# A change to a kernel

A Trainium2 kernel in raw Bass. Each change is traced through the code before it is run; then its result is given, and at the end why.

## The inputs

From the reference program:

~~~python
D_MODEL = 1024
BATCH = 1
SEQ = 1024
DEPTH = 2
DEC_BATCH = 8
DEC_SEQ = 1
PAST_LEN = 1024
PAGE_SIZE = 128
MIX_W = D_MODEL
POOL_W = MIX_W // 2
POOL_WINDOWS = (2, 4, 8, 16)
POOL_GROUPS = len(POOL_WINDOWS)
POOL_GC = POOL_W // POOL_GROUPS
POOL_HIST = max(POOL_WINDOWS) - 1
ATTN_W = MIX_W - POOL_W
HEAD_DIM = 64
VDIM = 2 * HEAD_DIM
N_HEADS = ATTN_W // VDIM
IN_W = POOL_W + 3 * ATTN_W
D_FF = 2816
CONV_W = 3
ROPE_THETA = 10000.0
Q_BLOCK = 128
EPS = 1e-6
kernel_name = "hymba_pool_diffattn_convffn_step"
F32 = jnp.float32
_drawn_inputs = setup_inputs
def setup_inputs(seed: int = 0) -> dict:
    key = jax.random.key(seed)
    ks = jax.random.split(key, 24)
    n = lambda i, shape: jax.random.normal(ks[i], shape, F32)
    n_pages = PAST_LEN // PAGE_SIZE
    n_used = DEC_BATCH * n_pages
    n_pool = n_used + max(1, n_used // 4)
    page_table = jax.random.permutation(ks[0], n_pool)[:n_used].reshape(DEC_BATCH, n_pages).astype(jnp.int32)
    return {
        "x_prompt": n(1, (BATCH, SEQ, D_MODEL)),
        "x_sample": n(2, (DEC_BATCH, DEC_SEQ, D_MODEL)),
        "cache_k": n(3, (DEPTH, n_pool, PAGE_SIZE, N_HEADS, VDIM)),
        "cache_v": n(4, (DEPTH, n_pool, PAGE_SIZE, N_HEADS, VDIM)),
        "state_pool": n(5, (DEPTH, DEC_BATCH, POOL_HIST, POOL_W)),
        "state_conv": n(6, (DEPTH, DEC_BATCH, CONV_W - 1, D_FF)),
        "page_table": page_table,
        "norm1_g": 1.0 + 0.02 * n(7, (DEPTH, D_MODEL)),
        "w_in": n(8, (DEPTH, D_MODEL, IN_W)) * D_MODEL ** -0.5,
        "pool_w": n(9, (DEPTH, POOL_GROUPS, POOL_GC, POOL_GC)) * POOL_GC ** -0.5,
        "pool_scale": 1.0 + 0.1 * n(10, (DEPTH, POOL_W)),
        "lam_q1": 0.1 * n(11, (DEPTH, HEAD_DIM)),
        "lam_k1": 0.1 * n(12, (DEPTH, HEAD_DIM)),
        "lam_q2": 0.1 * n(13, (DEPTH, HEAD_DIM)),
        "lam_k2": 0.1 * n(14, (DEPTH, HEAD_DIM)),
        "subln_g": 1.0 + 0.02 * n(15, (DEPTH, VDIM)),
        "w_out": n(16, (DEPTH, MIX_W, D_MODEL)) * MIX_W ** -0.5,
        "norm2_g": 1.0 + 0.02 * n(17, (DEPTH, D_MODEL)),
        "w_up": n(18, (DEPTH, D_MODEL, 2 * D_FF)) * D_MODEL ** -0.5,
        "conv_w": n(19, (DEPTH, CONV_W, D_FF)) * CONV_W ** -0.5,
        "conv_b": 0.01 * n(20, (DEPTH, D_FF)),
        "w_down": n(21, (DEPTH, D_FF, D_MODEL)) * D_FF ** -0.5,
        "final_g": 1.0 + 0.02 * n(22, (D_MODEL,)),
    }
def setup_inputs(seed=0):
    import zlib
    import numpy as np
    out = dict(_drawn_inputs(seed))
    spreads = {}
    factors = {'subln_g': 4.849, 'conv_b': 21.941, 'final_g': 8.065, 'norm2_g': 2.806}
    for name, (base, spread) in spreads.items():
        noise = np.random.default_rng([zlib.crc32(name.encode()), seed]).standard_normal(out[name].shape)
        drawn = base * np.exp(spread * noise) if base else spread * noise
        out[name] = __import__('jax').numpy.asarray(drawn.astype(out[name].dtype))
    for name, factor in factors.items():
        out[name] = (out[name] * factor).astype(out[name].dtype)
    return out
~~~

## The kernel

This version passes the check below. Parts that the changes do not touch are left out, as marked.

~~~python
import math
from contextlib import ExitStack
import numpy as np
import concourse.bass as bass
from concourse import mybir
F32 = mybir.dt.float32
F32R = mybir.dt.float32r
I32 = mybir.dt.int32
BF16 = mybir.dt.bfloat16
ALU = mybir.AluOpType
ACT = mybir.ActivationFunctionType
AX_X = mybir.AxisListType.X
P = 128
D_MODEL, SEQ, DEPTH, DEC_BATCH = 1024, 1024, 2, 8
PAST_LEN, PAGE_SIZE = 1024, 128
N_PAGES = PAST_LEN // PAGE_SIZE
RUN = 8
# ... lines 18 to 20 left out
N_HEADS, HEAD_DIM = 4, 64
# ... lines 22 to 26 left out
T = SEQ + DEC_BATCH
NT = 3
TW = T // NT
KC = D_MODEL // P
FC = D_FF // P
QT_N = SEQ // P
# ... lines 33 to 37 left out
U_K, U_Q, U_V = (lambda h: 4 + 3 * h), (lambda h: 5 + 3 * h), (lambda h: 6 + 3 * h)
U_O, U_Z, U_FFN = 16, 24, 25
U_LAYER = U_FFN + 3 * FC
CHUNKS, RAW_CHUNKS, CHUNK_AT = 6, 3, 18
# ... lines 42 to 75 left out
def constants():
# ... lines 77 to 83 left out
    put("rowsel", np.tile(np.eye(8), (2, 1)), slice(0, 16))
# ... lines 85 to 97 left out
    half = HEAD_DIM // 2
# ... lines 99 to 106 left out
def hybrid_decoder_kernel(nc, x_prompt, x_sample, cache_k, cache_v, state_pool, state_conv, page_table, w_in, pool_w,
# ... lines 108 to 110 left out
    with ExitStack() as ctx:
        SBUF_AT = [16512]
        def sb(name, shape, dt=F32):
            width = 2 if dt == BF16 else 4
            at = SBUF_AT[0]
            SBUF_AT[0] += -(-math.prod(shape[1:]) * width // 32) * 32
            return nc.alloc_sbuf_tensor_at(name, shape, dt, offset=at)
        def over(name, shape, at, dt=F32):
            return nc.alloc_sbuf_tensor_at(name, shape, dt, offset=at)
        def sem(name):
            return ctx.enter_context(nc.semaphore(name))
# ... lines 122 to 127 left out
        w_lo = sb("w_lo", [P, SLOTS, 1024], F32R)
        CON_AT = SBUF_AT[0]
        con = sb("con", [P, CON_W])
        par = sb("par", [P, DEPTH, P])
        mask = sb("mask", [P, 2, P], BF16)
        stat = sb("stat", [P, 2, 8])
        small = sb("small", [P, 48])
        nrs = sb("nrs", [P, QT_N + 1])
# ... lines 136 to 142 stand in the diff
        lam = sb("lam", [P, 16])
        pages = sb("pages", [P, DEC_BATCH], I32)
        idx = sb("idx", [P, DEPTH * N_HEADS, DEC_BATCH], I32)
        ARENA_AT = SBUF_AT[0]
        arena = sb("arena", [P, 15360])
        assert SBUF_AT[0] <= 229368, SBUF_AT[0]
        def area(at, width):
            return arena[:, at:at + width]
# ... lines 151 to 167 stand in the diff
        sq_buf = (area(9280, PAIRS * 2 * TW), area(12032, PAIRS * 2 * TW))
        pool_b = area(1032, 1167)
        u_ext = (area(4263, 1167), area(5430, 1167))
        pool_a = area(6597, 1167)
        hist = area(7764, 480).rearrange("p (h b j) -> p h b j", h=N_HEADS, b=8)
        pw = area(9280 + 4 * T, 512)
        pool_d = [area(9280 + T * h, T) for h in range(N_HEADS)]
        y_st = [area(2199, T)] + pool_d[:3]
# ... lines 176 to 187 left out
        bank = ctx.enter_context(nc.psum_tensor("bank", [P, 8, 512], F32))
        table_in, rope_in, params_in, lam_in_s, pages_in = (sem("table_in"), sem("rope_in"), sem("params_in"),
                                                            sem("lam_landed"), sem("pages_in"))
        x_in = [sem(f"x_in{i}") for i in range(QT_N + 1)]
        raw_in = [sem(f"raw_landed{i}") for i in range(SLOTS)]
        page_in = [sem(f"page_landed{i}") for i in range(4)]
        pw_in, st_in, sc_in, rot_in = (sem("pool_w_landed"), sem("state_pool_landed"), sem("state_conv_landed"),
                                       sem("rotated_landed"))
        k_out_s, v_out_s, ks_out_s, vs_out_s, u_out_s = (sem("k_stored"), sem("v_stored"), sem("k_sample_stored"),
                                                         sem("v_sample_stored"), sem("u_stored"))
        conv_out_s, pool_copy, y_out = sem("conv_stored"), sem("pool_copied"), sem("y_stored")
        y_spilled, o_spilled = sem("y_spilled"), [sem("o0_spilled"), sem("o1_spilled")]
        bank_full = [sem(f"bank{b}_full") for b in range(8)]
        bank_free = [sem(f"bank{b}_free") for b in range(8)]
        fg_full, fg_free = [sem("ffn0_full"), sem("ffn1_full")], [sem("ffn0_free"), sem("ffn1_free")]
        w_hi_done, w_lo_done = sem("w_hi_done"), sem("w_lo_done")
        chunk_hi, chunk_lo = sem("chunk_hi_done"), sem("chunk_lo_done")
        chunk_in = [sem(f"chunk{c}_landed") for c in range(RAW_CHUNKS, CHUNKS)]
        sq_done, sum_done, hi_done, lo_done = sem("sq_done"), sem("square_sums"), sem("act_hi_done"), sem("act_lo_done")
        norm_rs, norm_diag = sem("norm_rs"), sem("norm_diag")
        d_done, y_sent, roped, qk_done = (sem("pool_d_done"), sem("y_done"), sem("roped"), sem("self_scores"))
        q_spilled, q_spread = sem("q_spilled"), sem("q_spread")
        k_mul, k_red = sem("k_multiplied"), sem("k_reduced")
# ... lines 211 to 217 stand in the diff
                                                        sem("gate_lo_done"))
        dve_step, act_step, lam_sum, lam_exp = sem("dve_step"), sem("act_step"), sem("lam_sum"), sem("lam_exp")
        y_done, acc_done = sem("y_scaled"), sem("acc_done")
        def c_(name, rows=slice(None)):
            a, w = CON[name]
            return con[rows, a:a + w]
# ... lines 224 to 226 left out
        def sl(n, width):
# ... lines 228 to 231 left out
        ident, ones = c_("ident"), c_("ones")
        cos, sin = c_("cos"), c_("sin")
        def cols(t):
            return slice(t * TW, (t + 1) * TW)
        def tile_of(i):
            return cols(T_ORDER[i])
        def block_of(n):
            return (SEQ, DEC_BATCH) if n == QT_N else (ORDER[n] * P, P)
# ... lines 240 to 247 stand in the diff
                return 2 * QT_N - 1 - n
            return n
        USES, USE = [0] * 8, {}
        def claim(pe, name, b):
            USE[name] = (b, USES[b])
            if USES[b]:
                pe.wait_ge(bank_free[b], USES[b])
            USES[b] += 1
            return b
# ... lines 257 to 259 left out
        def full(eng, name):
            b, n = USE[name]
            eng.wait_ge(bank_full[b], n + 1)
            return b
        def freed(eng, name):
            b, n = USE[name]
            eng.wait_ge(bank_free[b], n + 1)
# ... lines 267 to 307 left out
                assert n < U_FFN + 2
                f_full(eng, ffn_use(l, 0, n - U_FFN - 1))
# ... lines 310 to 316 stand in the diff
        spill = nc.dram_tensor("mix_spill", [CHUNKS, P, T], F32).ap()
        q_rows = nc.dram_tensor("q_rows", [DEC_BATCH, P], F32).ap()
# ... lines 319 to 322 left out
        def _(pe):
# ... lines 324 to 328 left out
            for t in range(QT_N + 1):
# ... lines 330 to 335 left out
                ins.then_inc(bank_full[b], 1)
            def sums(ni, i):
# ... lines 338 to 342 left out
                ins.then_inc(bank_full[b], 1)
            def spread(ni, i):
                b = claim(pe, ("spread", ni, i), 7)
                pe.wait_ge(norm_diag, (ni * NT + i) * 2 + 2)
                pe.matmul(bank[:, b, 0:TW], ones, rb[:, tile_of(i)], start=True, stop=True).then_inc(bank_full[b], 1)
# ... lines 348 to 427 left out
            def scores(it, s):
# ... lines 429 to 443 left out
                for c, (b, rows) in enumerate(halves):
                    pe.matmul(last[c], mask[:, 0, :], mask[:, 1, :], start=False, stop=True
                              ).then_inc(bank_full[b], 1)
            def turn_p(it, s, r):
# ... lines 448 to 452 left out
                ins.then_inc(bank_full[b], 1)
            def weigh(it, s):
# ... lines 455 to 463 left out
                ins.then_inc(bank_full[b], 1)
            def turn_out(it, n):
                b = claim(pe, ("to", it, n), 6)
                if n == QT_N:
                    freed(pe, ("so", it))
                    pe.transpose(bank[:, b, 0:8], o_norm8, ident[0:8, 0:8]).then_inc(bank_full[b], 1)
                else:
                    freed(pe, ("o", it, n))
                    pe.transpose(bank[:, b, 0:P], o_norm, ident).then_inc(bank_full[b], 1)
            def turn_v(it, r, b):
                claim(pe, ("vt", it, r), b)
                l, h = it // N_HEADS, it % N_HEADS
                if r == 0:
                    freed(pe, ("g", l, U_V(h), NT - 1))
                for a in range(4):
                    i = 4 * r + a
                    ins = pe.transpose(bank[:, b, a * P:(a + 1) * P], v_T[:, i * P:(i + 1) * P], ident)
# ... lines 481 to 505 stand in the diff
                    freed(pe, ("sw", it))
                for j in range(4):
# ... lines 508 to 515 stand in the diff
                claim(pe, ("so", it), b)
                sel = c_("partsel")
                freed(pe, ("sv", it, 1))
# ... lines 519 to 524 stand in the diff
                    b = claim(pe, ("z", l, i, j), (1, 4)[j % 2])
                    if i == 0 and j == 0:
                        idle(pe, 2)
                        unit_ready(l, U_Z)
                    for a in range(2):
                        m = 2 * j + a
                        for n_, (w, x) in enumerate(((w_hi, act_hi), (w_lo, act_hi), (w_hi, act_lo))):
                            ins = pe.matmul(bank[:, b + a, 0:TW], w_of(w, l, U_Z, m), x[:, KC - 1, tile_of(i)],
                                            start=(n_ == 0), stop=(n_ == 2))
                    ins.then_inc(bank_full[b], 1)
            for l in range(DEPTH):
# ... lines 536 to 540 left out
                ins.then_inc(bank_full[b], 1)
# ... lines 542 to 567 left out
                ins.then_inc(bank_full[b], 1)
# ... lines 569 to 571 left out
                ins.then_inc(bank_full[b], 1)
# ... lines 573 to 576 left out
                pe.matmul(bank[0:16, b, QT_N:QT_N + 1], rb16[:, :], ident[:, 0:1], start=True, stop=True
                          ).then_inc(bank_full[b], 1)
# ... lines 579 to 588 left out
                for h in range(N_HEADS):
                    it = l * N_HEADS + h
                    final = h == N_HEADS - 1
# ... lines 592 to 597 left out
                    for s in range(QT_N):
# ... lines 599 to 601 left out
                        elif not final:
                            scores(it + 1, 0)
                        turn_p(it, s, 0)
                        if s == 7 and not final:
                            small_q(it + 1)
                        take(fill, part)
# ... lines 608 to 613 stand in the diff
                            turn_out(it - 1, QT_N - 1)
                        if s == 0:
                            turn_v(it, 0, 7)
                            turn_v(it, 1, 6)
                            small_v(it)
# ... lines 619 to 627 stand in the diff
                        if s == 7 and not final:
                            small_k(it + 1)
                        if final and s == 0:
                            weigh(it, s)
# ... lines 632 to 637 stand in the diff
                            sample_out(it, next(banks))
                        if not (final and s == 0):
                            weigh(it, s)
# ... lines 641 to 673 left out
                def state_rows(c):
                    pe.wait_ge(sc_in, (l * FC + c + 1) * 16)
                    pe.wait_ge(bank_free[6], T6_FFN[l] + c)
                    pe.matmul(bank[:, 6, 0:16], conv_st[:, :], ident[0:16, 0:16], start=True, stop=True
                              ).then_inc(bank_full[6], 1)
                def new_rows(c):
                    pe.wait_ge(taps0, l * FC + c + 1)
                    pe.wait_ge(bank_free[7], T7_FFN[l] + c)
                    pe.transpose(bank[0:26, 7, 0:P], ext_tail, ident).then_inc(bank_full[7], 1)
# ... lines 683 to 750 left out
        def _(sp):
# ... lines 752 to 779 left out
            def load_chunk(l, c):
# ... lines 781 to 789 left out
                else:
# ... lines 791 to 798 left out
                    sp.dma_start(chunk_buf(l, c), spill[c]).then_inc(chunk_in[c - RAW_CHUNKS], 16)
            def rotate(it, n):
# ... lines 801 to 813 left out
                for a in range(4):
                    to = 32 * (a ^ 1)
                    sp.dma_start(rot[to:to + 32, :], src[32 * a:32 * a + 32, :]).then_inc(rot_in, 16)
            def store_k(it):
                l, h = it // N_HEADS, it % N_HEADS
                for r in range(2):
                    freed(sp, ("kt", it, r))
                sp.dma_start(k_new_prompt[l, 0, :, :, h, :].rearrange("t p d -> p t d"), k_tok).then_inc(k_out_s, 16)
            def spread_q(it):
                l, h = it // N_HEADS, it % N_HEADS
                freed(sp, ("qs", it))
                if it:
# ... lines 826 to 832 stand in the diff
                sp.wait_ge(q_spilled, 16 * (it + 1))
                sp.dma_start(bq[:, 0:1024], q_rows.rearrange("b d -> (b d)").rearrange("(a n) -> a n", a=1)
                             .broadcast_to([P, 1024])).then_inc(q_spread, 16)
            def store_small_k(it):
                l, h = it // N_HEADS, it % N_HEADS
                freed(sp, ("ks", it))
                sp.dma_start(k_new_sample[l, :, 0, h, :], ks_out).then_inc(ks_out_s, 16)
            def store_v(it):
# ... lines 841 to 845 left out
                sp.dma_start(v_new_sample[l, :, 0, h, :], v_dup[0:8, :]).then_inc(vs_out_s, 16)
# ... lines 847 to 850 left out
            def spill_out(it):
                for m in range(QT_N + 1):
                    freed(sp, ("to", it, m))
                sp.dma_start(spill[N_HEADS + it % N_HEADS], q_buf[it % 2]).then_inc(o_spilled[it % N_HEADS], 16)
# ... lines 855 to 963 left out
        def _(pool):
# ... lines 965 to 983 left out
            def rms(it, n):
                pool.wait_ge(att_sq, it * (QT_N + 1) + turn_of(it, n) + 1)
                if n == QT_N:
                    ss, eps = ss8, c_("eps", slice(0, 8))
                else:
                    pool.wait_ge(eps_done, it * QT_N + n + 1)
                    ss, eps = stat[:, n % 2, 6:7], stat[:, n % 2, 3:4]
# ... lines 991 to 1014 left out
            for l in range(DEPTH):
# ... lines 1016 to 1031 left out
                for h in range(N_HEADS):
                    it = l * N_HEADS + h
                    final = h == N_HEADS - 1
# ... lines 1035 to 1095 left out
        def _(act):
            class Steps:
# ... lines 1098 to 1103 left out
                def then(self, ins):
                    act.wait_ge(act_step, self(ins))
# ... lines 1106 to 1117 left out
            def norm(ni, gains, added):
# ... lines 1119 to 1131 left out
                def take_sums(i):
# ... lines 1133 to 1137 left out
                    act.activation(nrs[0:rows, at + 2:at + 3], bank[0:rows, b, 2:3], ACT.Identity,
                                   bias=c_("eps_d", slice(0, rows))).then_inc(bank_free[b], 1)
                def take_rb(i):
                    b = full(act, ("spread", ni, i))
                    act.activation(rb[:, tile_of(i)], bank[:, b, 0:TW], ACT.Copy).then_inc(bank_free[b], 1)
# ... lines 1143 to 1157 left out
            act.dma_start(lam_in[:, :, :].rearrange("p n x -> p (n x)"),
                          lambdas.broadcast_to([P, 4 * DEPTH * HEAD_DIM])).then_inc(lam_in_s, 16)
            act.dma_start(pages[:, :], page_table).then_inc(pages_in, 16)
            def raw(it, name, n, t, dst):
                l = it // N_HEADS
                b = full(act, ("g", l, n, t))
                act.activation(dst[:, cols(t)], bank[:, b, 0:TW], ACT.Copy).then_inc(bank_free[b], 1)
# ... lines 1165 to 1167 left out
            def take_q(it, t):
# ... lines 1169 to 1172 left out
                    act.wait_ge(o_spilled[h - 2], 16 * (l + 1))
                raw(it, "q", U_Q(h), t, q_buf[it % 2])
            def take_v(it, t):
# ... lines 1176 to 1184 stand in the diff
                for r in range(2):
                    b = full(act, ("kt", it, r))
                    if r == 0 and h == 0:
                        act.wait_ge(d_done, (l + 1) * N_HEADS)
                    act.activation(k_tok[:, 4 * r:4 * r + 4, :], bank[:, b, :].rearrange("p (a b) -> p a b", a=4), ACT.Copy
                                   ).then_inc(bank_free[b], 1)
            def take_small_k(it):
# ... lines 1192 to 1195 left out
                act.activation(ks_out, bank[0:8, b, 0:P], ACT.Copy).then_inc(bank_free[b], 1)
            def take_small_v(it):
                l, h = it // N_HEADS, it % N_HEADS
# ... lines 1199 to 1205 stand in the diff
                if it:
                    act.wait_ge(q_spilled, 16 * it)
                act.activation(q_out, bank[0:8, b, 0:P], ACT.Copy).then_inc(bank_free[b], 1)
            def exps(it, s):
# ... lines 1210 to 1213 left out
                act.activation(probs[s % 2][:, 0:width], flat(b0)[:, 0:width], ACT.Exp, bias=st[:, 0:1], scale=-1.0,
                               accum_out=st[:, 4:5]).then_inc(bank_free[b0], 1)
                act.wait_ge(att_bias, it * 2 * QT_N + 2 * s + 2)
                act.activation(flat(b1)[:, 0:width], flat(b1)[:, 0:width], ACT.Exp, bias=st[:, 1:2], scale=-1.0,
                               accum_out=st[:, 5:6]).then_inc(exp1_done, 1)
            def square(it, n):
                if n == QT_N:
                    b = full(act, ("so", it))
                    act.activation(rows_out[0:8, :], bank[0:8, b, 0:P], ACT.Square, accum_out=ss8).then_inc(att_sq, 1)
# ... lines 1223 to 1226 left out
            def take_p(it, s, r):
                n = P * len(rounds(ORDER[s])[r])
                b = full(act, ("p", it, s, r))
                act.activation(a_T[:, r, 0:n], bank[:, b, 0:n], ACT.Copy).then_inc(bank_free[b], 1)
            def take_out(it, n):
# ... lines 1232 to 1235 left out
                if h == N_HEADS - 1:
                    act.activation(act_hi[:, KC - 1, at:at + width], bank[:, b, 0:width], ACT.Copy, scale=gain
                                   ).then_inc(mix_hi_done, 1)
# ... lines 1239 to 1256 stand in the diff
            def chunk_high(l, c):
                if c == 0:
                    unit_used(act, l, U_V(N_HEADS - 1))
                if c < RAW_CHUNKS:
                    landed(act, raw_chunk(l, c))
                elif c < CHUNKS:
                    act.wait_ge(chunk_in[c - RAW_CHUNKS], 16 * (l + 1))
# ... lines 1264 to 1266 left out
                act.activation(act_hi[:, c, :], chunk_buf(l, c), ACT.Copy).then_inc(chunk_hi, 1)
# ... lines 1268 to 1272 left out
            def take_u_rows(l):
                b = full(act, ("ut", l))
                freed(act, ("state", l))
                act.activation(u_rows[0:POOL_HIST, :], bank[0:POOL_HIST, b, :], ACT.Copy).then_inc(bank_free[b], 1)
                b = full(act, ("us", l))
                act.activation(u_rows[32:40, :], bank[0:8, b, :], ACT.Copy).then_inc(bank_free[b], 1)
            for l in range(DEPTH):
# ... lines 1280 to 1296 left out
                if l == 0:
                    act.wait_ge(lam_sum, 1)
                    act.activation(lam[:, 4:8], lam[:, 0:4], ACT.Exp).then_inc(lam_exp, 1)
# ... lines 1300 to 1326 left out
                for h in range(N_HEADS):
                    it = l * N_HEADS + h
# ... lines 1329 to 1334 stand in the diff
                            square(it - 1, QT_N - 1)
                            square(it - 1, QT_N)
                        take_p(it, s, 0)
                        if s == 7 and not final:
                            take_small_q(it + 1)
                        if s + 1 < QT_N or not final:
# ... lines 1341 to 1353 left out
                        if s == 0:
                            take_small_v(it)
                            if h:
                                take_out(it - 1, QT_N)
                            if final:
# ... lines 1359 to 1369 stand in the diff
                        if s == 7 and not final:
                            take_small_k(it + 1)
                        if final:
# ... lines 1373 to 1402 left out
                def conv(c, u):
                    f_freed(act, u)
                    act.activation(conv_c, ext[:, 2:1050], ACT.Identity, bias=p_at("conv_b", l, c),
                                   scale=p_at("conv_w", l, c + 2 * FC)).then_inc(taps0, 1)
                def silu(c):
# ... lines 1408 to 1411 left out
                    act.activation(gate[:, SEQ:T], conv_c[:, 1026:1048:3], ACT.Silu).then_inc(silu_done, 1)
                def store_conv(c):
                    act.wait_ge(bank_full[7], T7_FFN[l] + c + 1)
                    if not (isinstance(c, int) and l * FC + c == 0):
                        act.wait_ge(conv_out_s, (l * FC + c) * 48)
                    act.activation(conv_out, bank[0:26, 7, 0:P], ACT.Copy).then_inc(bank_free[7], 1)
                    act.wait_ge(bank_free[7], T7_FFN[l] + c + 1)
                    act.dma_start(conv_new_prompt[l, 0, :, sl(c * P, P)], conv_out[0:2, :]).then_inc(conv_out_s, 16)
# ... lines 1420 to 1444 left out
            for i in range(NT):
# ... lines 1446 to 1452 left out
                for k in range(KC):
                    act.activation(resid[:, k, tile_of(i)], resid[:, k, tile_of(i)], ACT.Copy,
                                   scale=p_at("final_g", 0, k)).then_inc(y_done, 1)
# ... lines 1456 to 1458 left out
            for i in range(NT):
# ... lines 1460 to 1462 left out
                act.activation(nrs[0:rows, at + 2:at + 3], bank[0:rows, b, 2:3], ACT.Identity,
                               bias=c_("eps_d", slice(0, rows))).then_inc(bank_free[b], 1)
# ... lines 1465 to 1476 left out
        def _(dve):
            class Steps:
# ... lines 1479 to 1484 left out
                def then(self, ins):
                    dve.wait_ge(dve_step, self(ins))
# ... lines 1487 to 1543 left out
            def norm(ni, gains, add_pair):
# ... lines 1545 to 1551 left out
                def tree(i):
                    dve.wait_ge(sq_done, (ni * NT + i + 1) * PAIRS)
                    sq = sq_buf[i % 2]
                    for width in (PAIRS * TW, 2 * TW, TW):
                        ins = dve.tensor_tensor(sq[:, 0:width], sq[:, 0:width], sq[:, width:2 * width], ALU.add)
# ... lines 1557 to 1678 left out
            def combine(it, s):
# ... lines 1680 to 1688 left out
                dve.scalar_tensor_tensor(out=pr, in0=flat(b)[:, 0:width], scalar=st[:, 7:8], in1=pr, op0=ALU.mult,
                                         op1=ALU.add).then_inc(bank_free[b], 1)
                dve.tensor_scalar(st[:, 3:4], st[:, 4:5], VDIM * EPS, st[:, 4:5], ALU.mult, ALU.mult
                                  ).then_inc(eps_done, 1)
            def normalise(it, n):
                dve.wait_ge(att_rms, it * (QT_N + 1) + turn_of(it, n) + 1)
                if n == QT_N:
                    b = USE["so", it][0]
                    dve.tensor_scalar(o_norm8, bank[0:8, b, 0:P], ss8, None, ALU.mult).then_inc(bank_free[b], 1)
# ... lines 1698 to 1701 left out
            def mix_low(l, n):
# ... lines 1703 to 1705 left out
                dve.scalar_tensor_tensor(out=act_lo[:, KC - 1, at:at + width], in0=bank[:, b, 0:width],
                                         scalar=p_at("subln_g", l, 0),
                                         in1=act_hi[:, KC - 1, at:at + width].bitcast(F32),
                                         op0=ALU.mult, op1=ALU.subtract).then_inc(bank_free[b], 1)
            def k_sum(it, b):
                dve.wait_ge(k_mul, it * DEC_BATCH + b + 1)
                src = page[:, b % 4, :, :].rearrange("p j (c d) -> p j c d", c=2)
                dve.tensor_reduce(s_score[:, :, b, :].rearrange("p c j -> p j c"), src, AX_X, ALU.add
                                  ).then_inc(k_red, 1)
            def take_v(it, r):
# ... lines 1716 to 1718 left out
                    if it % N_HEADS == 0:
                        dve.wait_ge(u_out_s, 32 * (it // N_HEADS + 1))
                b = full(dve, ("vt", it, r))
# ... lines 1722 to 1737 stand in the diff
                rows = resid[:, m, cols(t)]
                dve.tensor_tensor(rows, bank[:, b, 0:TW], rows, ALU.add).then_inc(bank_free[b], 1)
            def chunk_low(l, c):
                dve.wait_ge(chunk_hi, l * (CHUNKS + 1) + c + 1)
                dve.tensor_tensor(act_lo[:, c, :], chunk_buf(l, c), act_hi[:, c, :].bitcast(F32), ALU.subtract
                                  ).then_inc(chunk_lo, 1)
            for l in range(DEPTH):
                def add_down(i, j):
                    if l:
# ... lines 1747 to 1749 left out
                        dve.tensor_tensor(rows, grp(u[0])[:, 0:2, :], rows, ALU.add).then_inc(fg_free[u[0]], 1)
# ... lines 1751 to 1762 left out
                for h in range(N_HEADS):
                    it = l * N_HEADS + h
                    final = h == N_HEADS - 1
                    for s in range(QT_N):
                        after = (it, s + 1) if s + 1 < QT_N else (it + 1, 0)
                        follows = s + 1 < QT_N or not final
# ... lines 1769 to 1775 stand in the diff
                            normalise(it - 1, QT_N - 1)
                            normalise(it - 1, QT_N)
                        if s == 6 and not final:
# ... lines 1779 to 1782 left out
                            take_v(it, 0)
                            take_v(it, 1)
                        if final and s >= 1:
                            for n in slices_in(s, FILL_OUT, SLICE_OUT, 0):
                                add_out(l, n)
                            mix_low(l, s - 1)
                        if final and s == 0:
                            for c in range(CHUNKS + 1):
                                chunk_low(l, c)
# ... lines 1792 to 1800 stand in the diff
                        elif s == 6:
                            rope_q_sum(it + 1)
# ... lines 1803 to 1808 left out
                def add_z(i, j):
# ... lines 1810 to 1813 left out
                    dve.tensor_tensor(rows, bank[:, b:b + 2, 0:TW], rows, ALU.add).then_inc(bank_free[b], 1)
                for _ in norm(2 * l + 1, lambda k: p_at("norm2_g", l, k), add_z):
                    pass
                def take_a(c, u):
                    rows = ext[:, 1026:1050].rearrange("p (b j) -> p b j", b=8)
                    dve.wait_ge(bank_full[6], T6_FFN[l] + c + 1)
# ... lines 1820 to 1830 left out
                def taps(c):
                    dve.wait_ge(taps0, l * FC + c + 1)
                    dve.scalar_tensor_tensor(out=conv_c, in0=ext[:, 1:1049], scalar=p_at("conv_w", l, c + FC),
                                             in1=conv_c, op0=ALU.mult, op1=ALU.add).then_inc(tap1, 1)
                    dve.wait_ge(tap1, l * FC + c + 1)
                    dve.scalar_tensor_tensor(out=conv_c, in0=ext[:, 0:1048], scalar=p_at("conv_w", l, c),
                                             in1=conv_c, op0=ALU.mult, op1=ALU.add).then_inc(conv_done, 1)
# ... lines 1838 to 1843 left out
                def low_gate(c, hi, lo):
                    dve.wait_ge(g_hi_done, l * FC + c + 1)
                    dve.tensor_tensor(lo[:, :], gate, hi[:, :].bitcast(F32), ALU.subtract).then_inc(g_lo_done, 1)
# ... lines 1847 to 1878 left out
            def last_tree(i):
                dve.wait_ge(sq_done, (ni * NT + i + 1) * PAIRS)
                sq = sq_buf[i % 2]
                for width in (PAIRS * TW, 2 * TW, TW):
                    ins = dve.tensor_tensor(sq[:, 0:width], sq[:, 0:width], sq[:, width:2 * width], ALU.add)
# ... lines 1884 to 1944 left out
~~~

## The check

Each version is built for the chip and then run in the instruction-level simulator with its race detector on. The run must end, and the outputs must be finite and agree with the reference within bounds. A version can fail by a data race, a semaphore race, a deadlock, NaN or inf, wrong values, a read of memory that it has not written, or a refusal by the build. The simulator fills memory that was never written with NaN and refuses most reads of bytes that still belong to an earlier tile.

## Change 1, to the kernel above

~~~diff
--- before.py
+++ after.py
@@ -136,7 +136,7 @@
         rsv = sb("rsv", [P, QT_N + 1])
         rb16 = sb("rb16", [P, 16])
         rows_out = sb("rows_out", [P, P])
-        v_dup = sb("v_dup", [16, P])
+        v_dup = sb("v_dup", [8, P])
         conv_st = sb("conv_st", [16, P])
         parts_b = sb("parts_b", [P, P])
         utail = sb("utail", [P, 4, 23])
@@ -151,17 +151,19 @@
         q_buf = (area(1032, T), area(2064, T))
         k_buf = (area(0, T), area(3096, T))
         rot = area(4128, T)
-        v_T = area(5160, 1040)
+        v_T = area(5160, T)
         k_tok = area(5160, 1024).rearrange("p (a b) -> p a b", a=QT_N)
         v_tok = area(6200, 1024).rearrange("p (a b) -> p a b", a=QT_N)
         a_T = area(7224, 1024).rearrange("p (a b) -> p a b", a=2)
         bq = area(8248, T)
-        soft = bq[0:16, 0:1025]
+        soft = bq[:, 0:144].rearrange("p (c b j) -> p c b j", c=2, b=8)
+        soft_min, soft_sum, soft_row = bq[:, 144:160], bq[:, 160:176], bq[0:16, 176:177]
+        soft_diag, soft_own = bq[0:16, 184:200], bq[:, 280:296]
+        wts = bq[:, 200:272].rearrange("p (j b) -> p j b", j=RUN + 1)
         probs = (area(9280, 1024), area(10304, 512))
         page = area(10816, 4096).rearrange("p (s t d) -> p s t d", s=4, t=RUN)
         o_norm, o_norm8 = area(14912, P), area(15040, P)[0:8]
         junk = area(15168, P)
-        wts = area(15296, 64)
         parts_a = con[:, CON["causal"][0]:CON["causal"][0] + P]
         s_score = parts_b[:, :].rearrange("p (c b j) -> p c b j", c=2, b=8)
         rb = area(8248, T)
@@ -211,7 +213,9 @@
         att_bias, exp1_done, eps_done, att_sq, att_rms = (sem("att_bias"), sem("exp1_done"), sem("att_eps"),
                                                           sem("att_squares"), sem("att_rms"))
         mix_hi_done, rms_sum = sem("mix_hi_done"), sem("rms_sum")
-        soft_bias, soft_exp, soft_sel = sem("soft_bias"), sem("soft_exp_done"), sem("soft_sel")
+        soft_min_done, soft_diag_done = sem("soft_min_done"), sem("soft_diag_done")
+        soft_exp, soft_sum_done = sem("soft_exp_done"), sem("soft_sum_done")
+        diag8_done = sem("self_weights_done")
         idx_ready, par_ready = sem("idx_ready"), sem("par_ready")
         ext_done, taps0, tap1, conv_done = sem("ext_done"), sem("tap2_done"), sem("tap1_done"), sem("conv_done")
         silu_done, scaled_done, g_hi_done, g_lo_done = (sem("silu_done"), sem("gate_scaled"), sem("gate_hi_done"),
@@ -240,8 +244,7 @@
         u_hist = [u[:, 1039:1167].rearrange("p (b j) -> p b j", b=8) for u in u_ext]
         q_out, ks_out, conv_out = rows_out[32:40, :], rows_out[64:72, :], rows_out[96:122, :]
         qk8, comp8 = small[:, 0:8], small[:, 8:24].rearrange("p (c b) -> p c b", c=2)
-        sel8, diag8 = small[0:16, 24:32], small[0:16, 32:40]
-        soft_m, soft_l, ss8 = small[0:16, 40:41], small[0:16, 41:42], small[0:8, 42:43]
+        diag8, ss8 = small[0:8, 32:40], small[0:8, 42:43]
         neg_lam = [lam[:, 10 + l:11 + l] for l in range(DEPTH)]
         def turn_of(it, n):
             if it % N_HEADS == N_HEADS - 1 and n >= QT_N - 1:
@@ -310,7 +313,7 @@
         def chunk_buf(l, c):
             if c < RAW_CHUNKS:
                 return w_raw[:, raw_chunk(l, c) % SLOTS, :]
-            return (rot, k_buf[0], v_T[:, 0:T], q_buf[0])[c - RAW_CHUNKS]
+            return (rot, k_buf[0], v_T, q_buf[0])[c - RAW_CHUNKS]
         def slot_of(l, n):
             return (l * U_LAYER + n) % SLOTS
         N_POOL = cache_k.shape[0] // (DEPTH * N_HEADS * GROUPS)
@@ -481,25 +484,22 @@
                 ins.then_inc(bank_full[b], 1)
             def small_v(it):
                 b = claim(pe, ("vs", it), 6)
-                pe.transpose(bank[0:16, b, 0:P], v_T[:, SEQ:T + 8], ident).then_inc(bank_full[b], 1)
-            def turn_sample_scores(it):
-                for r in range(2):
-                    b = claim(pe, ("ss", it, r), 7 - r)
-                    if r == 0:
-                        pe.wait_ge(k_red, (it + 1) * DEC_BATCH)
-                    for a in range(4):
-                        ins = pe.transpose(bank[0:16, b, a * P:(a + 1) * P], s_score[:, :, :, 4 * r + a], ident)
-                    ins.then_inc(bank_full[b], 1)
-                b = claim(pe, ("ss", it, 2), 7)
+                pe.transpose(bank[0:8, b, 0:P], v_T[:, SEQ:T], ident).then_inc(bank_full[b], 1)
+            def turn_minima(it):
+                b = claim(pe, ("sm", it), 6)
+                pe.wait_ge(soft_min_done, it + 1)
+                pe.transpose(bank[0:16, b, 0:P], soft_min, ident).then_inc(bank_full[b], 1)
+            def spread_minima(it):
+                b = claim(pe, ("sl", it), 6)
                 pe.wait_ge(qk_done, it + 1)
-                pe.matmul(bank[0:16, b, 0:1], comp8, ones[:, 0:1], start=True, stop=True).then_inc(bank_full[b], 1)
-            def sample_weights(it):
+                pe.matmul(bank[:, b, 16:32], ones, comp8, start=True, stop=True)
+                pe.wait_ge(soft_diag_done, it + 1)
+                pe.matmul(bank[:, b, 0:16], ones[0:16, :], soft_diag, start=True, stop=True
+                          ).then_inc(bank_full[b], 1)
+            def spread_sums(it):
                 b = claim(pe, ("sw", it), 6)
-                pe.wait_ge(soft_sel, it + 1)
-                for j in range(N_PAGES):
-                    ins = pe.matmul(bank[:, b, j * 8:j * 8 + 8], soft[:, j * P:(j + 1) * P], sel8,
-                                    start=True, stop=True)
-                ins.then_inc(bank_full[b], 1)
+                pe.wait_ge(soft_sum_done, it + 1)
+                pe.matmul(bank[:, b, 0:16], ones, soft_sum, start=True, stop=True).then_inc(bank_full[b], 1)
             def sample_values(it, half):
                 b = claim(pe, ("sv", it, half), 6)
                 if half == 0:
@@ -508,8 +508,8 @@
                     page_landed(pe, it, DEC_BATCH + 4 * half + j)
                 for t in range(RUN):
                     for j in range(4):
-                        at = t * 8 + 4 * half + j
-                        ins = pe.matmul(bank[32 * j:32 * j + 1, b, 0:P], wts[:, at:at + 1], page[:, j, t, :],
+                        at = 4 * half + j
+                        ins = pe.matmul(bank[32 * j:32 * j + 1, b, 0:P], wts[:, t, at:at + 1], page[:, j, t, :],
                                         start=(t == 0), stop=(t == RUN - 1))
                 ins.then_inc(bank_full[b], 1)
             def sample_out(it, b):
@@ -519,6 +519,7 @@
                 pe.matmul(bank[0:8, b, 0:P], sel[:, 0:8], parts_a, start=True, stop=False)
                 pe.matmul(bank[0:8, b, 0:P], sel[:, 8:16], parts_b[:, :], start=False, stop=False)
                 freed(pe, ("vs", it))
+                pe.wait_ge(diag8_done, it + 1)
                 pe.matmul(bank[0:8, b, 0:P], diag8, v_dup[:, :], start=False, stop=True).then_inc(bank_full[b], 1)
             def z_tile(l, i):
                 for j in range(PAIRS):
@@ -608,6 +609,8 @@
                         if len(rounds(ORDER[s])) > 1:
                             turn_p(it, s, 1)
                         take(fill, part)
+                        if s == 5:
+                            spread_sums(it)
                         if s >= 1:
                             turn_out(it, s - 1)
                         elif h:
@@ -619,9 +622,8 @@
                             if h:
                                 turn_out(it - 1, QT_N)
                         if s == 4:
-                            turn_sample_scores(it)
+                            turn_minima(it)
                         if s == 5:
-                            sample_weights(it)
                             if not final:
                                 turn_k(it + 1, 0, 6)
                                 turn_k(it + 1, 1, 7)
@@ -632,6 +634,8 @@
                         if s == 5:
                             sample_values(it, 0)
                         take(fill, counts[s] - 2 * part)
+                        if s == 4:
+                            spread_minima(it)
                         if s == 6:
                             sample_values(it, 1)
                         if s == 7:
@@ -826,7 +830,8 @@
                     sp.wait_ge(q_spread, 16 * it)
                 sp.dma_start(q_rows, q_out).then_inc(q_spilled, 16)
                 if h:
-                    full(sp, ("sw", it - 1))
+                    full(sp, ("sv", it - 1, 1))
+                    sp.wait_ge(diag8_done, it)
                 else:
                     full(sp, ("rsv", l))
                     sp.wait_ge(d_done, (l + 1) * N_HEADS)
@@ -1176,9 +1181,6 @@
                 l, h = it // N_HEADS, it % N_HEADS
                 if t == 0:
                     act.wait_ge(k_out_s, 16 * (it + 1))
-                if t == NT - 1:
-                    b = full(act, ("g", l, U_V(h), t))
-                    step(act.activation(v_T[:, T:T + 8], bank[:, b, TW - 8:TW], ACT.Copy))
                 raw(it, "v", U_V(h), t, v_T)
             def take_k_tok(it):
                 l, h = it // N_HEADS, it % N_HEADS
@@ -1199,7 +1201,7 @@
                 b = full(act, ("vs", it))
                 if it:
                     act.wait_ge(vs_out_s, 16 * it)
-                act.activation(v_dup[:, :], bank[0:16, b, 0:P], ACT.Copy, scale=rsv[0:16, QT_N:QT_N + 1]
+                act.activation(v_dup[:, :], bank[0:8, b, 0:P], ACT.Copy, scale=rsv[0:8, QT_N:QT_N + 1]
                                ).then_inc(bank_free[b], 1)
             def take_small_q(it):
                 b = full(act, ("qs", it))
@@ -1239,18 +1241,9 @@
                 else:
                     act.activation(q_buf[it % 2][:, at:at + width], bank[:, b, 0:width], ACT.Copy, scale=gain
                                    ).then_inc(bank_free[b], 1)
-            def take_sample_scores(it):
-                for r in range(2):
-                    b = full(act, ("ss", it, r))
-                    act.activation(soft[:, 512 * r:512 * r + 512], bank[0:16, b, :], ACT.Copy).then_inc(bank_free[b], 1)
-                b = full(act, ("ss", it, 2))
-                act.activation(soft[:, PAST_LEN:PAST_LEN + 1], bank[0:16, b, 0:1], ACT.Copy).then_inc(bank_free[b], 1)
             def soft_exps(it):
-                act.wait_ge(soft_bias, it + 1)
-                act.activation(soft, soft, ACT.Exp, bias=soft_m, scale=-1.0, accum_out=soft_l).then_inc(soft_exp, 1)
-            def take_weights(it):
-                b = full(act, ("sw", it))
-                act.activation(wts, bank[:, b, 0:64], ACT.Copy).then_inc(bank_free[b], 1)
+                freed(act, ("sl", it))
+                act.activation(soft, soft, ACT.Exp, scale=-1.0).then_inc(soft_exp, 1)
             def take_values(it, half):
                 b = full(act, ("sv", it, half))
                 act.activation((parts_a, parts_b[:, :])[half], bank[:, b, 0:P], ACT.Copy).then_inc(bank_free[b], 1)
@@ -1329,6 +1322,8 @@
                     final = h == N_HEADS - 1
                     for s in range(QT_N):
                         after = (it, s + 1) if s + 1 < QT_N else (it + 1, 0)
+                        if s == 5:
+                            soft_exps(it)
                         if s >= 1:
                             square(it, s - 1)
                         elif h:
@@ -1359,11 +1354,7 @@
                                 for c in range(3, CHUNKS + 1):
                                     chunk_high(l, c)
                             split_hi(l, U_V(h + 1))
-                        if s == 4:
-                            take_sample_scores(it)
-                            soft_exps(it)
                         if s == 5:
-                            take_weights(it)
                             if not final:
                                 take_k_tok(it + 1)
                             take_values(it, 0)
@@ -1722,16 +1713,45 @@
                 dve.tensor_tensor(v_tok[:, 4 * r:4 * r + 4, :], bank[:, b, :].rearrange("p (a b) -> p a b", a=4),
                                   rsv[:, 4 * r:4 * r + 4].rearrange("p (a b) -> p a b", b=1).broadcast_to([P, 4, P]),
                                   ALU.mult).then_inc(bank_free[b], 1)
-            def soft_max(it):
-                freed(dve, ("ss", it, 2))
-                dve.tensor_reduce(soft_m, soft, AX_X, ALU.min).then_inc(soft_bias, 1)
+            def soft_minima(it):
+                dve.wait_ge(k_red, (it + 1) * DEC_BATCH)
+                dve.tensor_reduce(soft_min, s_score.rearrange("p c b j -> p (c b) j"), AX_X, ALU.min
+                                  ).then_inc(soft_min_done, 1)
+            def soft_least(it):
+                b = full(dve, ("sm", it))
+                dve.tensor_reduce(soft_row, bank[0:16, b, 0:P], AX_X, ALU.min).then_inc(bank_free[b], 1)
+                freed(dve, ("sm", it))
+                dve.tensor_scalar(soft_diag, ident[0:16, 0:16], soft_row, None, ALU.mult).then_inc(soft_diag_done, 1)
+            def soft_shift(it):
+                b = full(dve, ("sl", it))
+                past, least = bank[:, b, 0:16], bank[:, b, 32:48]
+                step.then(dve.tensor_copy(soft_own, bank[:, b, 16:32]))
+                step.then(dve.tensor_tensor(least, past, soft_own, ALU.min))
+                step.then(dve.tensor_tensor(soft.rearrange("p c b j -> p (c b) j")[:, :, 0:RUN],
+                                       s_score.rearrange("p c b j -> p (c b) j"),
+                                       least.rearrange("p (n a) -> p n a", a=1).broadcast_to([P, 16, RUN]),
+                                       ALU.subtract))
+                dve.tensor_tensor(soft.rearrange("p c b j -> p (c b) j")[:, :, RUN], soft_own, least,
+                                  ALU.subtract).then_inc(bank_free[b], 1)
+            def soft_sums(it):
+                dve.wait_ge(soft_exp, it + 1)
+                dve.tensor_reduce(soft_sum, soft.rearrange("p c b j -> p (c b) j")[:, :, 0:RUN], AX_X, ALU.add
+                                  ).then_inc(soft_sum_done, 1)
             def soft_weights(it):
                 l = it // N_HEADS
-                dve.wait_ge(soft_exp, it + 1)
-                step.then(dve.reciprocal(soft_l, soft_l))
-                step.then(dve.tensor_scalar(sel8, c_("rowsel", slice(0, 16)), soft_l, lam[0:16, 8 + l:9 + l], ALU.mult,
-                                            ALU.mult))
-                dve.tensor_scalar(diag8, sel8, soft[:, PAST_LEN:PAST_LEN + 1], None, ALU.mult).then_inc(soft_sel, 1)
+                b = full(dve, ("sw", it))
+                total, ratio = bank[:, b, 0:16], bank[:, b, 16:32].rearrange("p (c b a) -> p c b a", c=2, a=1)
+                second = bank[:, b, 64:136].rearrange("p (j b) -> p j b", b=8)
+                step.then(dve.tensor_tensor(total, total, soft.rearrange("p c b j -> p (c b) j")[:, :, RUN], ALU.add))
+                step.then(dve.reciprocal(bank[:, b, 16:32], total))
+                step.then(dve.tensor_scalar(bank[:, b, 24:32], bank[:, b, 24:32], neg_lam[l], None, ALU.mult))
+                step(dve.tensor_tensor(second.rearrange("p j b -> p b j"), soft[:, 1, :, :],
+                                       ratio[:, 1].broadcast_to([P, 8, RUN + 1]), ALU.mult))
+                step.then(dve.tensor_tensor(wts.rearrange("p j b -> p b j"), soft[:, 0, :, :],
+                                            ratio[:, 0].broadcast_to([P, 8, RUN + 1]), ALU.mult))
+                dve.tensor_tensor(wts, wts, second, ALU.add).then_inc(bank_free[b], 1)
+                freed(dve, ("sw", it))
+                dve.tensor_tensor(diag8, ident[0:8, 0:8], wts[0:8, RUN, :], ALU.mult).then_inc(diag8_done, 1)
             def add_out(l, n):
                 m, t = divmod(n, NT)
                 b = full(dve, ("g", l, U_O + m, t))
@@ -1769,7 +1789,7 @@
                         if follows:
                             maxima(*after)
                         if s == 5:
-                            soft_weights(it)
+                            soft_sums(it)
                         if s >= 1:
                             normalise(it, s - 1)
                         elif h:
@@ -1792,9 +1812,13 @@
                         for b in ((0, 1), (2, 3), (4,), (5, 6), (7,), (), (), ())[s]:
                             k_sum(it, b)
                         if s == 4:
+                            soft_minima(it)
+                            soft_least(it)
                             if not final:
                                 rope_k(it + 1)
-                            soft_max(it)
+                            soft_shift(it)
+                        if s == 5:
+                            soft_weights(it)
                         if final:
                             for n in slices_in(s, FILL_OUT, SLICE_OUT, 1):
                                 add_out(l, n)
~~~

### Trace

1. Hunks in order.
 - `v_dup` shrinks to 8 rows.
 - Arena: `v_T` becomes T wide. `soft`, `soft_min`, `soft_sum`, `soft_row`, `soft_diag`, `wts` and `soft_own` become pieces of `bq`.
 - Semaphores: `soft_bias` and `soft_sel` go. `soft_min_done`, `soft_diag_done`, `soft_sum_done` and `diag8_done` come.
 - `diag8` becomes `small[0:8, 32:40]`; `sel8`, `soft_m` and `soft_l` go.
 - `chunk_buf` uses `v_T`.
 - PE: uses "ss" (banks 7, 6, 7) go; "sm" and "sl" on bank 6 come; "sw" on bank 6 is now `spread_sums`. `sample_values` reads `wts[:, t, at]`, and `sample_out` waits for `diag8_done`.
 - PE order: `spread_sums` before `turn_out(it, 4)` at s = 5, `turn_minima` at s = 4, `spread_minima` after the last fill of s = 4.
 - SP: `spread_q` waits for "sv" half 1 and `diag8_done`.
 - ACT: the copy into `v_T[:, T:T+8]`, `take_sample_scores` and `take_weights` go; `soft_exps` moves to the head of s = 5.
 - DVE: new soft functions. `soft_sums` sits early in s = 5, `soft_weights` at its end.

2. Layout of `bq` (T = 1032): soft 0..144, minima 144..160, sums 160..176, row 176, diagonal 184..200, weights 200..272, own 280..296. None overlap. Does anything overwrite a `bq` still being multiplied? `soft_minima` opens with `dve.wait_ge(k_red, (it + 1) * DEC_BATCH)`, and each `k_sum` first waits for its `k_mul`, so all eight products are finished. Within a layer, the next broadcast into `bq` follows `full(sp, ("sv", it - 1, 1))` (PE has read `wts`) and `sp.wait_ge(diag8_done, it)` (DVE has read row RUN). Both ends are ordered.

3. Shapes and operands. `s_score` has 2*8*8 = 128 columns, so the minimum over j gives [P, 16]. Its transpose is [16, P] in bank 6, reduced to `soft_row` [16, 1]. `freed(dve, ("sm", it))` waits for that reduce before `soft_diag` reads the row. `ones[0:16, :]` against the diagonal puts all 16 minima on every partition at columns 0:16, and `ones` against `comp8` puts the self scores at 16:32. Both use start=True on one bank. The Trainium skill's PSUM page says that `first_mm` clears the bits and not the data, and neither product is added to later, so both results stay.

4. Could a DVE instruction of `soft_shift` take two PSUM inputs? `least` takes `past` (PSUM) and `soft_own` (SBUF copy). The two subtractions each pair an SBUF operand with `least`. In `soft_weights`, `total` pairs PSUM with soft, `second` and the first product pair soft with `ratio`, and the last sum pairs `wts` with `second`. One PSUM input each, with fp32 writes. Dependent operations use `step.then`. The one plain `step(` writes `second`; the following `step.then` waits for a later count of the same counter, which includes it.

5. Values: stored scores are negated, since the old form was exp(-x + min). The new form subtracts the minimum and applies scale -1.0, which is the same number. Weights are first half / sum plus second half times `neg_lam` / sum, matching the old `rowsel` combination in form. `wts[0:8, RUN, :]` times the identity picks the weight of batch b on row b, against `v_dup` rows 0:8. The duplicate value rows 8:16 are no longer needed, which agrees with the narrower `v_T`.

6. Bank 6 counts: "sm" is freed once in `soft_least`, "sl" once in `soft_shift`, "sw" once by the last `wts` sum. Every claim has one free. Next comes whether each free can be reached.

7. s = 4, non-final head. PE: `turn_out(it, 3)` on bank 6, then `turn_minima`, fill, `spread_minima`. DVE: `normalise(it, 3)`, `k_sum(it, 7)`, `soft_minima`, `soft_least`, `rope_k`, `soft_shift`. `soft_least` needs only `turn_minima`, and frees the bank that "sl" claims. `soft_shift` now waits until after the last fill of s = 4. On the final head, `add_out` of slice 1 follows it in DVE order. Whether that fill needs a bank freed by slice 1 depends on FILL_OUT and SLICE_OUT, which are left out; this stays open.

8. s = 5, non-final head (it = 0). ACT `soft_exps` waits for "sl" freed, which DVE does at the end of its s = 4. DVE `soft_sums` follows `soft_exp`. PE `spread_sums` claims bank 6 for "sw". PE then reaches `turn_out(it, 4)`, whose `claim(pe, ("to", it, n), 6)` waits for `bank_free[6]` to count the free of "sw". That free is the last `wts` sum in DVE's `soft_weights`. Between `soft_sums` and `soft_weights` on a non-final head, the printed DVE lines are `normalise(it, 4)` and no read of the "to" bank. DVE can proceed to `soft_weights`, bank 6 is freed and PE resumes.

9. s = 5, final head (it = 3, layer 0). Is there a DVE wait for the "to" result between those two calls? The printed order is:
 - `soft_sums(it)`
 - `normalise(it, s - 1)`
 - `if final and s >= 1:` some `add_out`, then `mix_low(l, s - 1)`
 - `k_sum` (an empty tuple at s = 5)
 - `if s == 5: soft_weights(it)`

 `mix_low(l, 4)` reads `bank[:, b, 0:width]`, the transposed output slice, and `act_hi[:, KC - 1, ...]`. On a final head, ACT's `take_out` writes `act_hi` from that same bank and increments only `mix_hi_done`; `mix_low` does the `bank_free[b]` increment.

10. The opening lines of `mix_low` are left out. Whichever signal they use, bank full or `mix_hi_done`, it can come only after PE's `turn_out(3, 4)` has written bank 6. Its use of `act_hi` from ACT rests on the same transpose. `turn_of` names exceptions only for n >= 7, so slice 4 is not shifted elsewhere.

11. The loop at it = 3, s = 5:
 - PE: `spread_sums(3)` fills bank 6. `turn_out(3, 4)` waits for "sw" to be freed.
 - DVE: stands in `mix_low(0, 4)`, waiting for what `turn_out(3, 4)` produces. `soft_weights(3)`, the only freer of "sw", lies behind it in the same stream.
 - ACT: `take_out(3, 4)` needs the same transpose and frees nothing of "sw".

 Could an old free of bank 6 satisfy the claim? The claim waits for `USES[6]`, the count of all earlier uses including "sw", and each is freed once. The cycle has no exit.

12. The former order is the contrast: `sample_weights` stood after `turn_out(it, 4)` on PE, and ACT freed "sw". DVE's old `soft_weights` ran before `mix_low` and claimed no bank. The move to before `turn_out`, with a DVE free at the end of the step, closes the cycle.

13. Weighing. Layout, shapes, operands and arithmetic hold in the printed lines. The possible stall of step 7 remains unproved. The cycle of step 11 is certain on every schedule, at the last head of the first layer, before any output could be compared. The forecast is a deadlock between PE and DVE over bank 6.

Verdict before the run: it deadlocks (chance of passing: 5 in 100).

### Result

The version deadlocked.

~~~text
DeadlockException: Deadlock detected!
simulate(): machine quiescent with 19 timeline(s) still parked — deadlock:
  core 0 I-10314: parked on SemWait { wait: SyncWait { sync_type: semaphore, id: 142, ant_name: Some("bank6_full"), wait_mode: sem_ge_imm, wait_value: Some(121), wait_reg: None }, receive_overhead_ns: 8 }
  core 0 I-11685: parked on SemWait { wait: SyncWait { sync_type: semaphore, id: 142, ant_name: Some("bank6_full"), wait_mode: sem_ge_imm, wait_value: Some(120), wait_reg: None }, receive_overhead_ns: 8 }
  core 0 I-13933: parked on SemWait { wait: SyncWait { sync_type: semaphore, id: 182, ant_name: Some("mix_hi_done"), wait_mode: sem_ge_imm, wait_value: Some(5), wait_reg: None }, receive_overhead_ns: 7 }
[cut]
~~~

## Trying a fix

Step 11 found it: `mix_hi_done` 5 fits DVE in `mix_low(0, 4)`; `bank6_full` 120 and 121 are likely awaited for "to" (3, 4) and "sv" (3, 0). PE's own line is cut. `spread_sums` must follow `turn_out(it, 4)`, so that `mix_low` can pass first.

~~~diff
--- before.py
+++ after.py
@@ -610,6 +610,4 @@
                             turn_p(it, s, 1)
                         take(fill, part)
-                        if s == 5:
-                            spread_sums(it)
                         if s >= 1:
                             turn_out(it, s - 1)
@@ -625,4 +623,5 @@
                             turn_minima(it)
                         if s == 5:
+                            spread_sums(it)
                             if not final:
                                 turn_k(it + 1, 0, 6)
~~~

Bank 6 now goes to "to", "sw", then `turn_k` or `sample_values`, and DVE serves the first two in that order. DVE reached `mix_low(0, 4)`, so the earlier fill and `add_out` calls already advance without `soft_weights`; slice 1 follows it. Claims and frees keep their totals. The remaining risk is a race or wrong value after the first layer's last head, or a stall of step 7's kind in layer 1. A pass is likely. Chance of passing: 85 in 100.

The patched version passed the check.

The run confirms that with "sw" claimed behind `turn_out(it, 4)` both layers reach the end with values in bounds; it was not run on a chip. The patch cures the fault. It gives up the early place of `spread_sums` on every head, though step 8 finds no cycle on a non-final one: moving it on the final head alone would keep that place elsewhere. Nor does `spread_sums` have to move at all: on the final head, `soft_weights` put directly before `mix_low` on DVE would free "sw" ahead of the wait. Moving `spread_sums` on the final head alone was not run. On a non-final head ACT's `take_out`, not DVE, frees "to"; DVE frees both "to" and "sw" only on the final head.

## Why change 1 failed

The deciding rule comes from the code: an engine stream that waits for a result must not hold, behind that wait, the free which the producer needs. Before the change ACT's `take_weights` gave that free, and PE claimed "sw" only after the transpose.

A chip would be harmed too: the waits are in the program, and the Trainium skill's page on debugging hangs names unsatisfiable semaphore waits as a cause. Not run on a chip.

The trace in hindsight. The forecast of a deadlock was right. Steps 9 to 11 decided it. Step 10 rested on the left-out opening of `mix_low` but argued either signal; the message, which names no engine, fits `mix_hi_done`. Step 7 left open a stall at `s == 4` on the final head, from fills with unprinted counts. The stop belongs to `s == 5`, so layer 0's final head had passed `s == 4`, and the patched version keeps that order and ran through both layers. Step 8's clean non-final heads agree with the stop coming first at this head.

To carry over. When a PE use of a PSUM bank is moved ahead of another use of the same bank, or its free is moved later or to another engine, find the instruction that frees the first, and check that its engine does not first wait for something made from the second. Repeat this for the branch of the loop, here `final`, that adds such a wait.
